# A change to a kernel

A Trainium2 kernel in Tile. Each change is traced through the code before it is run; then its result is given, and at the end why.

## The inputs

From the reference program:

~~~python
D_MODEL = 1024
BATCH = 1
SEQ = 512
DEPTH = 2
MEM_LEN = 256
N_MIXERS = 3
HEAD_DIM = 64
N_MIX_HEADS = 12
MIX_WIDTH = N_MIX_HEADS * HEAD_DIM
N_MEM_HEADS = 4
MEM_WIDTH = N_MEM_HEADS * HEAD_DIM
OUT_WIDTH = MIX_WIDTH + MEM_WIDTH
Q_BLOCK = 128
MLA_Q_RANK = 256
MLA_KV_RANK = 128
MLA_NOPE_DIM = 64
MLA_ROPE_DIM = 32
MLA_QK_DIM = MLA_NOPE_DIM + MLA_ROPE_DIM
MLA_V_DIM = 64
ROPE_THETA = 10000.0
MOBA_BLOCK = 256
MOBA_TOPK = 3
D_FF = 2816
CONV_WIDTH = 3
EPS = 1e-6
POS_OFFSET_MAX = 1024
FOX_IN = 3 * MIX_WIDTH + N_MIX_HEADS + MEM_WIDTH
MLA_IN = MLA_Q_RANK + MLA_KV_RANK + MLA_ROPE_DIM + MEM_WIDTH
MOBA_IN = 3 * MIX_WIDTH + MEM_WIDTH
DEPTH_2 = 1
ATTN_WIDTH = D_MODEL // 2
N_Q_HEADS = ATTN_WIDTH // HEAD_DIM
N_KV_HEADS = N_Q_HEADS // 4
Q_PER_KV = N_Q_HEADS // N_KV_HEADS
WINDOW = 128
BLOCK = 128
CONV_CH = D_MODEL // 4
CONV_WIDTH_2 = 31
MEM_WIDTH_2 = D_MODEL // 4
N_MEM_HEADS_2 = MEM_WIDTH_2 // HEAD_DIM
MIX_WIDTH_2 = ATTN_WIDTH + CONV_CH + MEM_WIDTH_2
def setup_inputs(seed=0):
    out = dict(first_inputs(seed))
    for name, value in second_inputs(seed + 1).items():
        if name != "x":
            out[name + "_2"] = value
    return out
def setup_inputs(seed=0):
    import zlib
    import numpy as np
    out = dict(_drawn_inputs(seed))
    spreads = {}
    factors = {'mem_norm': 8.0,
     'mem_q_gain': 8.0,
     'mem_k_gain': 8.0,
     'fox_q_gain': 4.802,
     'fox_k_gain': 4.248,
     'mla_qa_norm': 8.0,
     'mla_kva_norm': 5.012,
     'mla_q_gain': 8.0,
     'mla_k_gain': 8.0,
     'ffn_conv_b': 5.217,
     'g_ffn1_2': 3.58,
     'g_mix_2': 3.976,
     'g_q_2': 8.0,
     'g_k_2': 8.0,
     'sinks_2': 200.0,
     'b_dw_2': 33.816,
     'g_conv_ln_2': 30.685,
     'b_conv_ln_2': 64.0,
     'g_mem_2': 8.0,
     'g_mq_2': 8.0,
     'g_mk_2': 8.0,
     'g_ffn2_2': 3.858}
    for name, (base, spread) in spreads.items():
        noise = np.random.default_rng([zlib.crc32(name.encode()), seed]).standard_normal(out[name].shape)
        drawn = base * np.exp(spread * noise) if base else spread * noise
        out[name] = jnp.asarray(drawn.astype(out[name].dtype))
    for name, factor in factors.items():
        out[name] = (out[name] * factor).astype(out[name].dtype)
    return out
~~~

## The kernel

This version passes the check below. Parts that the changes do not touch are left out, as marked.

~~~python
import concourse.bass as bass
import concourse.tile as tile
from concourse import mybir
F = mybir.dt.float32
R = mybir.dt.float32r
BF = mybir.dt.bfloat16
I32 = mybir.dt.int32
AF = mybir.ActivationFunctionType
ALU = mybir.AluOpType
AX = mybir.AxisListType
P = 128
S = 512
NT = S // P
D = 1024
KT = D // P
# ... lines 16 to 24 left out
for _n in ("norm_mix0", "norm_ffn0", "norm_mix1", "norm_ffn1", "mem_norm",
           "g_ffn1", "g_mix", "g_mem", "g_ffn2"):
    _pc(_n, KT)
# ... lines 28 to 46 left out
_cc("sel64", 2)
# ... lines 48 to 50 left out
NRES = sum(v[1] for v in _CCOLS.values())
# ... lines 52 to 56 left out
def setup(tc, k, a, pools):
    nc = tc.nc
    k.nc, k.tc, k.a = nc, tc, a
    k.cp, k.wp, k.ps = pools
    k.par = k.cp.tile([P, NPAR], F, name="par")
    k.con = k.cp.tile([P, NRES], F, name="con")
    xt = [k.cp.tile([P, 2, S], F, name=f"xT{i}") for i in range(KT // 2)]
    k.xT2, k.xT = xt, [xt[i // 2][:, i % 2] for i in range(KT)]
    k.xH = [k.cp.tile([P, S], R, name=f"xgH{i}") for i in range(KT)]
    k.xL = [k.cp.tile([P, S], R, name=f"xgL{i}") for i in range(KT)]
# ... lines 67 to 75 left out
    k.memv = k.cp.tile([P, 2, 2, 4, 64], R, name="memv")
    k.wn = 0
    k.pool_weights = False
    nc.scalar.dma_start(k.par, a["par"])
    nc.vector.memset(k.eps, EPS)
    nc.vector.memset(k.one, 1.0)
# ... lines 82 to 97 stand in the diff
    return k.par[:, o + j:o + j + (n or w)]
def con(k, name):
    o, w = _CCOLS[name]
    return k.con[:, o:o + w]
def phase_con(k, pool, name):
    o, w = _CCOLS[name]
    t = pool.tile([P, w], F, tag="c_" + name, name="c_" + name, bufs=1)
    k.nc.scalar.dma_start(t, k.a["con"][:, o:o + w])
    return t
def weights(k, ap, nk, w=P, pool=None):
# ... lines 108 to 111 left out
    if pool is None:
# ... lines 113 to 119 left out
    eng = nc.gpsimd if k.pool_weights else nc.vector
# ... lines 121 to 126 left out
def fm_steps(k, ps, chunks, xh, xl, n=S):
    nc = k.nc
    tot = sum(c[1] for c in chunks)
    kk = 0
    for ap, nk in chunks:
        wh, wl = weights(k, ap, nk)
        for j in range(nk):
            s, e = kk == 0, kk == tot - 1
            nc.tensor.matmul(ps[:, :n], wh[:, j], xh[kk], start=s, stop=False)
            nc.tensor.matmul(ps[:, :n], wh[:, j], xl[kk], start=False, stop=False)
            nc.tensor.matmul(ps[:, :n], wl[:, j], xh[kk], start=False, stop=e)
            kk += 1
            yield 0.65
def fm(k, ps, chunks, xh, xl, n=S):
    run(fm_steps(k, ps, chunks, xh, xl, n))
def run(steps):
    for _ in steps:
        pass
def chain(*streams):
    for s in streams:
        yield from s
def take(gen, cost):
    while cost > 0:
        c = next(gen, None)
        if c is None:
            return
        cost -= c
        yield c
def merge(*streams):
    live = [[0.0, w, g] for g, w in streams if g is not None]
    while live:
        cur = min(live, key=lambda s: s[0] / s[1])
        try:
            cur[0] += next(cur[2]) or 0.3
        except StopIteration:
            live.remove(cur)
def psum(k, tag, name, shape=(P, S), dt=F):
    bufs = {"acc": 2, "st": 1, "sc": 2, "tp": 2, "av": 1}[tag]
    return k.ps.tile(list(shape), dt, tag=tag, name=name, bufs=bufs)
def tmp(k, pool, nm, dt=F):
    return pool.tile([P, S], dt, tag="t", name=nm, bufs=k.tb)
def rsqrt(k, pool, out, ms, nm, shape):
    nc = k.nc
    if shape[-1] > 64:
        y, z = (tmp(k, pool, nm + c)[:, :shape[-1]] for c in "yz")
    else:
        y, z = (pool.tile(list(shape), F, tag=f"rs{c}{shape[-1]}", name=nm + c, bufs=2) for c in "yz")
    np_ = shape[0]
    nc.scalar.activation(y, ms, AF.Ln, bias=k.eps[:np_])
    nc.scalar.activation(y, y, AF.Exp, scale=-0.5)
    nc.vector.scalar_tensor_tensor(z, y, -0.5, y, op0=ALU.mult, op1=ALU.mult)
    nc.vector.scalar_tensor_tensor(z, ms, EPS, z, op0=ALU.add, op1=ALU.mult)
    nc.vector.scalar_tensor_tensor(out, z, 1.5, y, op0=ALU.add, op1=ALU.mult)
class Norm:
# ... lines 181 to 187 stand in the diff
        nc.vector.scalar_tensor_tensor(k.xL[i], k.xT[i], g, k.xH[i].bitcast(F),
                                       op0=ALU.mult, op1=ALU.subtract)
        if i == 0:
            nc.scalar.activation(self.ss, k.xT[i], AF.Square)
# ... lines 192 to 198 stand in the diff
        nc.tensor.matmul(ps, con(k, "ones1024"), self.ss, start=True, stop=True)
        rsqrt(k, pool, k.rbc, ps, self.nm, [P, S])
        if tok:
            pt = psum(k, "st", self.nm + "rt", (P, NT, P))
            for t in range(NT):
                nc.tensor.transpose(pt[:, t, :], k.rbc[:, t * P:(t + 1) * P], k.ident)
            nc.vector.tensor_copy(k.rT, pt[:, :, 0])
            nc.vector.tensor_mul(k.r2T, k.rT, k.rT)
def residual(k, pool, w, chunks_of, xh, xl, half, norm, out=None):
    nc = k.nc
    for f in range(KT):
        ps = psum(k, "acc", f"{w}o{f}")
        fm(k, ps, chunks_of(f), xh, xl)
        if half:
            nc.vector.scalar_tensor_tensor(k.xT[f], ps, 0.5, k.xT[f], op0=ALU.mult, op1=ALU.add)
        else:
            nc.vector.tensor_add(k.xT[f], ps, k.xT[f])
        if norm is not None:
            norm.feed(f, pool)
        if out is not None:
            nc.scalar.dma_start(out[:, f, :], k.xT[f])
class Output:
    def __init__(self, k, pool, nm, w, order, oh, ol, early):
        self.k, self.pool, self.nm, self.w, self.order = k, pool, nm, w, order
        self.oh, self.ol, self.early = oh, ol, early
    def part(self, f, lo, hi):
        k = self.k
        ps = psum(k, "acc", f"{self.nm}{lo}_{f}")
        ks = self.order[lo:hi]
        yield from fm_steps(k, ps, [(self.w[f, :, lo:hi], hi - lo)],
                            [self.oh[j] for j in ks], [self.ol[j] for j in ks])
        k.nc.vector.tensor_add(k.xT[f], ps, k.xT[f])
    def first(self):
        for f in range(KT):
            yield from self.part(f, 0, self.early)
            yield 0.1
    def second(self, norm):
        for f in range(KT):
            run(self.part(f, self.early, KT))
            if norm is not None:
                norm.feed(f, self.pool)
# ... lines 240 to 243 left out
def ffn_conv(k, pool, l, up, down, norm, mid=None):
# ... lines 245 to 247 left out
    for i in range(FT):
        cv = []
        for h in range(2):
            f = h * FT + i
            ps = psum(k, "acc", f"u{l}_{f}")
            fm(k, ps, [(up[f], KT)], k.xH, k.xL)
            u = tmp(k, pool, f"us{l}_{f}")
            nc.vector.tensor_mul(u, ps, k.rbc)
            c = tmp(k, pool, f"cv{l}_{f}")
            cw = lambda t: par(k, f"cw{l}", 3 * f + t, 1)
            nc.scalar.activation(c, u, AF.Identity, bias=par(k, f"cb{l}", f, 1), scale=cw(2))
            nc.vector.scalar_tensor_tensor(c[:, 1:], u[:, :S - 1], cw(1), c[:, 1:],
                                           op0=ALU.mult, op1=ALU.add)
            nc.vector.scalar_tensor_tensor(c[:, 2:], u[:, :S - 2], cw(0), c[:, 2:],
                                           op0=ALU.mult, op1=ALU.add)
            cv.append(c)
# ... lines 264 to 266 left out
    if mid is not None:
        mid()
    residual(k, pool, f"d{l}", down_chunks(down), hH, hL, False, norm)
def swiglu(k, pool, l, gate, up, down, norm, out=None, mid=None):
# ... lines 271 to 273 left out
    for i in range(FT):
        pg = psum(k, "acc", f"g{l}_{i}")
        fm(k, pg, [(gate[i], KT)], k.xH, k.xL)
        g = tmp(k, pool, f"gs{l}_{i}")
# ... lines 278 to 280 left out
        pu = psum(k, "acc", f"u{l}_{i}")
        fm(k, pu, [(up[i], KT)], k.xH, k.xL)
        c = tmp(k, pool, f"hc{l}_{i}")
        nc.vector.tensor_mul(c, pu, g)
        split(k, hH[i], hL[i], c)
    if mid is not None:
        mid()
    residual(k, pool, f"d{l}", down_chunks(down), hH, hL, True, norm, out)
def scores(k, sc, qh, ql, kh, kl, last=True):
    nc = k.nc
    nc.tensor.matmul(sc, qh, kh, start=True, stop=False)
    nc.tensor.matmul(sc, qh, kl, start=False, stop=False)
    nc.tensor.matmul(sc, ql, kh, start=False, stop=last)
def mask(k, sc, m):
    k.nc.tensor.matmul(sc, k.identb, m, start=False, stop=True)
def halves(k, pool, av, o, row, nm):
    nc = k.nc
    oth = 64 - row
    t = tmp(k, pool, nm)
    nc.scalar.copy(t[row:row + 64], av[oth:oth + 64])
    nc.vector.tensor_add(o[row:row + 64], av[row:row + 64], t[row:row + 64])
def pv(k, av, vt, ph, pl, spans):
    nc = k.nc
    for n, (j, lo, hi) in enumerate(spans):
        nc.tensor.matmul(av[:, lo:hi], vt(j), ph(j, lo, hi), start=n == 0, stop=False)
        nc.tensor.matmul(av[:, lo:hi], vt(j), pl(j, lo, hi), start=False,
                         stop=n == len(spans) - 1)
class Causal:
    FRONT, BACK = 2.6, 2.6
    def __init__(self, k, pool, nm, qk, vt, o, row, extra=None, scale=None, done=None):
        self.k, self.pool, self.nm, self.qk, self.vt = k, pool, nm, qk, vt
        self.o, self.row, self.extra, self.scale, self.done = o, row, extra, scale, done
    def e_at(self, i):
        return i * (i + 1) // 2 * P
    def front(self):
        k, pool, nm, nc = self.k, self.pool, self.nm, self.k.nc
        qh, ql, kh, kl = self.qk()
        scale = self.scale() if self.scale else None
        self.e = pool.tile([P, k.ew * P], F, tag="e", name=nm + "e", bufs=2)
        for i in range(NT):
            n = (i + 1) * P
            sl = slice(i * P, n)
            sc = psum(k, "sc", f"{nm}s{i}")
            scores(k, sc[:, :n], qh[:, sl], ql[:, sl], kh[:, :n], kl[:, :n], last=False)
            if self.extra is not None:
                self.extra(sc[:, :n], sl, n)
            mask(k, sc[:, sl], k.causb)
            yield 0.1 + 0.17 * n / P
            sm = pool.tile([P, 4], F, tag="sm", name=f"{nm}m{i}", bufs=4)
            e = self.e[:, self.e_at(i):self.e_at(i) + n]
            nc.vector.tensor_reduce(sm[:, 0:1], sc[:, :n], axis=AX.X, op=ALU.max, negate=True)
            if scale is None:
                nc.scalar.activation(e, sc[:, :n], AF.Exp, bias=sm[:, 0:1], accum_out=sm[:, 1:2])
            else:
                rr = scale(i)
                nc.vector.tensor_mul(sm[:, 2:3], sm[:, 0:1], rr)
                nc.scalar.activation(e, sc[:, :n], AF.Exp, bias=sm[:, 2:3], scale=rr,
# ... lines 338 to 344 stand in the diff
        for hf in range(2):
            pth = pool.tile([P, NT, 256], R, tag="pth", name=f"{nm}ph{hf}", bufs=2)
            ptl = pool.tile([P, NT, 256], R, tag="ptl", name=f"{nm}pl{hf}", bufs=2)
            for i in (2 * hf, 2 * hf + 1):
                ol = slice((i % 2) * P, (i % 2 + 1) * P)
# ... lines 350 to 365 left out
def token_stats(k, st, sq, sel, start=True, stop=True, rows=P):
    for t in range(NT):
        k.nc.tensor.matmul(st[:, t, :], sq[:rows, t * P:(t + 1) * P], sel, start=start, stop=stop)
def rr_small(k, pool, st, n, nm, out):
    nc = k.nc
    v = pool.tile([P, NT, n], F, tag=f"v{n}", name=nm + "v", bufs=2)
    nc.vector.tensor_tensor(v, st, k.r2T.unsqueeze(2).broadcast_to([P, NT, n]), op=ALU.mult)
    rsqrt(k, pool, out, v, nm, [P, NT, n])
    nc.vector.tensor_tensor(out, out, k.rT.unsqueeze(2).broadcast_to([P, NT, n]), op=ALU.mult)
def bc_rows(k, pool, rr, nm, groups):
    nc = k.nc
    ng = groups.stop - groups.start
    ex = tmp(k, pool, nm + "ex").rearrange("p (t g f) -> p t g f", t=NT, g=ng)
    nc.scalar.copy(ex, rr[:, :, groups].unsqueeze(3).broadcast_to([P, NT, ng, P // ng]))
    ps = psum(k, "st", nm + "bc")
# ... lines 381 to 390 left out
        for t, ps in enumerate(outs):
# ... lines 392 to 406 left out
def memory_kv(k, pool, m, memT, w_k, w_v, g, kn, v2, tiles):
    nc = k.nc
    xm, mh, ml = [], [], []
    while len(xm) < KT:
        i = len(xm)
        t = tiles(f"xm{m}_{i}", F)
        n = t.shape[1]
        nc.sync.dma_start(t, memT[:, i:i + n])
        th, tl = tiles(f"mh{m}_{i}", R), tiles(f"ml{m}_{i}", R)
        for j in range(n):
# ... lines 417 to 424 stand in the diff
        gi = par(k, g, i, 1)
        nc.scalar.activation(mh[i], xm[i], AF.Copy, scale=gi)
        nc.vector.scalar_tensor_tensor(ml[i], xm[i], gi, mh[i].bitcast(F),
                                       op0=ALU.mult, op1=ALU.subtract)
        if i == 0:
            nc.scalar.activation(ss, xm[i], AF.Square)
        else:
            q = tmp(k, pool, f"msq{m}_{i}")[:, :ML]
            nc.scalar.activation(q, xm[i], AF.Square)
            nc.gpsimd.tensor_add(ss, ss, q)
        yield 0.1
    ps = psum(k, "st", f"mms{m}")
    nc.tensor.matmul(ps[:, :ML], con(k, "ones1024"), ss, start=True, stop=True)
    rm = pool.tile([P, ML], F, tag="mrm", name=f"mr{m}", bufs=1)
    rsqrt(k, pool, rm, ps[:, :ML], f"mr{m}", [P, ML])
    yield 0.5
    pt = psum(k, "st", f"mrt{m}", (P, 2, P))
    for t in range(2):
        nc.tensor.transpose(pt[:, t, :], rm[:, t * P:(t + 1) * P], k.ident)
    rt = pool.tile([P, 2], F, tag="mrt", name=f"mrts{m}", bufs=1)
# ... lines 445 to 451 stand in the diff
        nc.vector.tensor_mul(u, pk[:, :ML], rm)
        q = tmp(k, pool, f"muq{m}_{t}")[:, :ML]
        nc.scalar.activation(q, u, AF.Square)
        yield 0.2
        p2 = psum(k, "st", f"mks{m}_{t}")
        nc.tensor.matmul(p2[:, :ML], blk, q, start=True, stop=True)
        rk = tmp(k, pool, f"mrk{m}_{t}")[:, :ML]
# ... lines 459 to 465 stand in the diff
    for t in range(2):
        vs = tmp(k, pool, f"mvs{m}_{t}")[:, :256]
        nc.scalar.activation(vs, pv_[:, t], AF.Copy, scale=rt[:, t:t + 1])
        v_split(k, pool, vs, v2[:, t], 2, f"mv{m}_{t}")
        yield 0.1
def gain_pair(k, pool, a, b, scale, nm):
    g = pool.tile([P, 1], F, tag="gp" + nm, name="gp" + nm, bufs=1)
    k.nc.vector.scalar_tensor_tensor(g, par(k, a), scale, par(k, b), op0=ALU.mult, op1=ALU.mult)
    return g
def scaled_split(k, hi, lo, src, g):
    nc = k.nc
    nc.scalar.activation(hi, src, AF.Copy, scale=g)
    nc.vector.scalar_tensor_tensor(lo, src, g, hi.bitcast(F), op0=ALU.mult, op1=ALU.subtract)
def memory_keys(k, pool, l, kn, g, bufs=2):
    h = pool.tile([P, 2, ML], R, tag="kh", name=f"mkh{l}", bufs=bufs)
    lo = pool.tile([P, 2, ML], R, tag="kl", name=f"mkl{l}", bufs=bufs)
    scaled_split(k, h, lo, kn, g)
    return h, lo
class TwoBlock:
    FRONT, BACK = 2.0, 1.8
    def softmax(self, pairs, blocks, msk=None):
        k, pool, nm, nc = self.k, self.pool, self.nm, self.k.nc
# ... lines 488 to 490 left out
        for u, (rows, rr, sink) in enumerate(pairs):
            sm = pool.tile([P, 12], F, tag="sm2", name=f"{nm}m{u}", bufs=4)
            sc = psum(k, "sc", f"{nm}s{u}", (P, 2, 256))[:, :, :n]
            for h, (qh, ql, kh, kl) in enumerate(rows):
                scores(k, sc[:, h], qh, ql, kh, kl, last=msk is None)
                if msk is not None:
                    mask(k, sc[:, h], msk)
                yield 0.4
            m = sm[:, 2:4]
            nc.vector.tensor_reduce(sm[:, 0:2], sc, axis=AX.X, op=ALU.max, negate=True)
            nc.vector.tensor_mul(m, sm[:, 0:2], rr)
            if sink is not None:
                nc.vector.tensor_tensor(m, m, sink[1], op=ALU.min)
            for h in range(2):
                nc.scalar.activation(ev[:, 2 * u + h, :n], sc[:, h], AF.Exp, bias=m[:, h:h + 1],
                                     scale=rr[:, h:h + 1], accum_out=sm[:, 4 + h:5 + h])
            yield 0.1
            if sink is not None:
                nc.vector.tensor_add(sm[:, 6:8], m, sink[0])
                nc.scalar.activation(sm[:, 6:8], sm[:, 6:8], AF.Exp)
                nc.vector.tensor_add(sm[:, 4:6], sm[:, 4:6], sm[:, 6:8])
# ... lines 512 to 518 stand in the diff
        for u in range(2):
            tp = psum(k, "tp", f"{nm}t{u}", (P, 2, 2, P))
            for h in range(2):
                for b in range(blocks):
                    nc.tensor.transpose(tp[:, h, b, :], ev[:, 2 * u + h, b * P:(b + 1) * P], k.ident)
            yield 0.44
            hi, lo = dst(u)
# ... lines 526 to 538 stand in the diff
            qh, ql = self.tiles(t)
# ... lines 540 to 560 stand in the diff
            r = slice(64 * h, 64 * h + 64)
            rows = [(qh[r, sl], ql[r, sl], kh[r, t], kl[r, t])
                    for sl in (slice(i * P, (i + 1) * P) for i in (i0, i0 + 1))]
            pairs.append((rows, rr[:, i0:i0 + 2, 2 * t + h], None))
        yield from self.softmax(pairs, 2)
    def back(self):
        k, pool, nm, nc, t = self.k, self.pool, self.nm, self.k.nc, self.t
        pth = pool.tile([P, 2, 2, 256], R, tag="pth", name=nm + "ph", bufs=2)
        ptl = pool.tile([P, 2, 2, 256], R, tag="ptl", name=nm + "pl", bufs=2)
        yield from self.turn(2, lambda u: [z[:, u].rearrange("p b (i q) -> p i b q", i=2)
# ... lines 571 to 578 left out
        x, y = tmp(k, pool, nm + "x")[:, :256], tmp(k, pool, nm + "y")[:, :256]
# ... lines 580 to 585 left out
def pipeline(jobs, background):
    for n in range(-1, len(jobs)):
        s = []
        if n >= 0:
            s.append((jobs[n].back(), jobs[n].BACK))
        if n + 1 < len(jobs):
            s.append((jobs[n + 1].front(), jobs[n + 1].FRONT))
        s += background.get(n, [])
        merge(*s)
def out_tiles(pool, l, n=KT):
# ... lines 596 to 599 left out
class Lazy:
    def __init__(self, pool, nm, bufs):
        self.pool, self.nm, self.bufs, self.t = pool, nm, bufs, {}
    def __setitem__(self, i, t):
        self.t[i] = t
    def __getitem__(self, i):
        if i not in self.t:
# ... lines 607 to 613 stand in the diff
    MV = pool.tile([P, 4, S], BF, name="foxmv")
    nc.gpsimd.memset(ST, 1.0)
    nc.gpsimd.memset(MV, 1.0)
    Vs = {}
    z = pool.tile([P, NT, NH], F, name="foxz")
    za = pool.tile([P, NT, NH], F, name="foxza")
    gk = gain_pair(k, pool, "fox_q", "fox_k", 0.125, "fox")
    def vgroup(g):
        ncol = 256 + (NH if g == 0 else 0)
        w = a["fox_v0"] if g == 0 else a["fox_v12"][g - 1]
        V = [pool.tile([P, 2, 4, 64], R, tag="r", name=f"foxv{g}_{t}", bufs=20) for t in range(NT)]
        Vs[g] = V
        if g == 0:
            outs = [psum(k, ("acc", "acc", "tp", "tp")[t], f"fv{g}_{t}")[:, :ncol]
                    for t in range(NT)]
            ks = (3, 3, 2)
        else:
            two = [psum(k, "acc", f"fv{g}_{t}", (P, 2, 256)) for t in range(2)]
            outs = [two[t // 2][:, t % 2] for t in range(NT)]
            ks = (4, 4)
        at = [sum(ks[:j]) for j in range(len(ks))]
        yield from v_tokens(k, k.xH, k.xL, [(w[:, j:j + n], n) for j, n in zip(at, ks)], outs, ncol,
                            share=1 if g == 0 else 2)
        for t, ps in enumerate(outs):
            vs = tmp(k, pool, f"fvs{g}_{t}")[:, :256]
            nc.scalar.activation(vs, ps[:, :256], AF.Copy, scale=k.rT[:, t:t + 1])
            v_split(k, pool, vs, V[t], 2, f"fv{g}_{t}")
            if g == 0:
                nc.vector.scalar_tensor_tensor(z[:, t], ps[:, 256:256 + NH], k.rT[:, t:t + 1],
                                               par(k, "b_f"), op0=ALU.mult, op1=ALU.add)
            yield 0.1
    def decay():
        nc.scalar.activation(za, z, AF.Abs)
        nc.scalar.activation(za, za, AF.Exp, scale=-1.0)
        nc.scalar.activation(za, za, AF.Ln, bias=k.one)
        nc.vector.scalar_tensor_tensor(z, z, 0.0, za, op0=ALU.min, op1=ALU.subtract)
        ps = psum(k, "st", "cum")
        tri = tmp(k, pool, "trif")
        nc.gpsimd.memset(tri, 1.0)
        nc.scalar.dma_start(tri[:, :P], a["con"][:, _CCOLS["tri"][0]:_CCOLS["tri"][0] + P])
        yield 0.1
        for s in range(NT):
            nc.tensor.matmul(ps[:NH, s * P:], z[:, s, :], tri[:, :S - s * P],
                             start=s == 0, stop=s == NT - 1)
            yield 0.6
        c = tmp(k, pool, "cumr")[:NH]
        cb = pool.tile([NH, 2, 3, S], BF, tag="pth", name="cumb", bufs=2)
        nc.vector.tensor_copy(c, ps[:NH])
        for j in range(3):
            nc.vector.tensor_copy(cb[:, 0, j], c)
            if j < 2:
                nc.vector.tensor_sub(c, c, cb[:, 0, j])
        nc.vector.tensor_scalar(cb[:, 1], cb[:, 0], -1.0, None, op0=ALU.mult)
        for b in range(3):
            for j in range(3):
                o = 32 * b + j
                nc.sync.dma_start(ST[o + 3:o + 4], cb[b::3, 0, j])
                nc.sync.dma_start(MV[o:o + 1], cb[b::3, 1, j])
    qk = {}
    def pair(p):
        st = psum(k, "st", f"fst{p}", (P, NT, 4))
        us = []
        for n, w in ((0, a["fox_k"]), (1, a["fox_q"])):
            ps = psum(k, "acc", f"fqk{p}_{n}")
            yield from fm_steps(k, ps, [(w[p], KT)], k.xH, k.xL)
            u = pool.tile([P, S], F, tag="uq", name=f"fu{p}_{n}", bufs=2)
            sq = tmp(k, pool, f"fsq{p}_{n}")
            nc.scalar.copy(u, ps)
            nc.scalar.activation(sq, ps, AF.Square)
            yield 0.1
            for tt in range(NT):
                nc.tensor.matmul(st[:, tt, 2 * n:2 * n + 2], sq[:, tt * P:(tt + 1) * P],
                                 con(k, "sel64"), start=True, stop=True)
            yield 0.9
            us.append(u)
        rr = pool.tile([P, NT, 4], F, tag="rr", name=f"frr{p}", bufs=2)
        rr_small(k, pool, st, 4, f"frr{p}", rr)
        hl = []
        for n in range(2):
            bc = bc_rows(k, pool, rr, f"fbc{p}_{n}", slice(2 * n, 2 * n + 2))
            if n == 0:
                nc.vector.scalar_tensor_tensor(us[n], bc, gk, us[n], op0=ALU.mult, op1=ALU.mult)
            else:
                nc.vector.tensor_mul(us[n], bc, us[n])
            t = "kq"[n]
            h = pool.tile([P, S], R, tag=t + "h", name=f"f{t}h{p}", bufs=2)
            lo = pool.tile([P, S], R, tag=t + "l", name=f"f{t}l{p}", bufs=2)
            split(k, h, lo, us[n])
            hl.append((h, lo))
            yield 0.5
        qk[p] = hl[1] + hl[0]
    def head(hd):
        p, h = divmod(hd, 2)
        r = slice(64 * h, 64 * h + 64)
        def extra(sc, sl, n):
            b = slice(32 * (hd % 3), 32 * (hd % 3) + 6)
            nc.tensor.matmul(sc, ST[b, hd // 3, sl], MV[b, hd // 3, :n], start=False, stop=False)
        def o():
            if h == 0:
                os_[p] = pool.tile([P, S], F, tag="o", name=f"fo{p}", bufs=1)
            return os_[p]
        return Causal(k, pool, f"f{hd}", lambda: [z[r] for z in qk[p]],
                      lambda j: Vs[p // 2][j][:, p % 2, 2 * h:2 * h + 2, :].rearrange("p a b -> p (a b)"),
# ... lines 717 to 747 stand in the diff
    f, ph = fr[:, col:col + 1], fr[:, col + 1:col + 2]
    inv = 0.15915494309189535
    magic = 12582912.0
    ang = tmp(k, pool, nm + "a")
    q = tmp(k, pool, nm + "q")
    nc.vector.tensor_scalar(ang, pos, f, None, op0=ALU.mult)
    nc.vector.tensor_scalar(q, ang, inv, ph, op0=ALU.mult, op1=ALU.add)
    nc.vector.tensor_scalar(q, q, magic, None, op0=ALU.add)
    nc.vector.tensor_scalar(q, q, magic, None, op0=ALU.subtract)
    for c in (6.28125, 0.0019350051879882812, 3.019915981956753e-07):
        nc.vector.scalar_tensor_tensor(ang, q, -c, ang, op0=ALU.mult, op1=ALU.add)
    pi2 = pool.tile([P, 1], F, tag="pi2", name=nm + "p", bufs=1)
    nc.vector.tensor_scalar(pi2, ph, 6.283185307179586, None, op0=ALU.mult)
# ... lines 761 to 763 left out
def load_pos(k, pool, ap, nm):
    nc = k.nc
    pi = tmp(k, pool, nm + "i", I32)
    pf = tmp(k, pool, nm + "f")
# ... lines 768 to 770 left out
def tables(k, pool, ph):
    m = ph == "mix2"
    pf = load_pos(k, pool, k.a["pos2" if m else "pos1"], ph + "p")
    for i in range(2):
        sin_table(k, pool, pf, 4 * m + 2 * i, f"{ph}t{i}", k.tab[i])
def logs(k):
    k.tc.keep_in_program_order(k.nc.scalar.preload_act_table_set("natural_log_exp_and_others"))
def mla(k, pool, a, norm):
# ... lines 779 to 781 left out
    gk = gain_pair(k, pool, "mla_q", "mla_k", 96.0 ** -0.5, "mla")
# ... lines 783 to 786 left out
    def proj(i, nm):
        ps = psum(k, "acc", nm)
        fm(k, ps, [(a["mla_in"][i], KT)], k.xH, k.xL)
        return ps
    ones128, ones256 = phase_con(k, pool, "ones128"), phase_con(k, pool, "ones256")
    def latent(tiles, ones, g, nm):
        ss = psum(k, "st", nm + "ss")
        for n, i in enumerate(tiles):
            ps = proj(i, f"lp{i}")
            lat[i] = pool.tile([P, S], F, tag="uq", name=f"lat{i}", bufs=2)
            nc.vector.tensor_mul(lat[i], ps, k.rbc)
            sq = tmp(k, pool, f"lsq{i}")
            nc.scalar.activation(sq, lat[i], AF.Square)
            nc.tensor.matmul(ss, ones, sq, start=n == 0, stop=n == len(tiles) - 1)
        rl = tmp(k, pool, nm + "rl")
        rsqrt(k, pool, rl, ss, nm, [P, S])
        for n, i in enumerate(tiles):
            nc.vector.scalar_tensor_tensor(lat[i], lat[i], par(k, g, n, 1), rl,
                                           op0=ALU.mult, op1=ALU.mult)
            split(k, latH[i], latL[i], lat[i])
    latent([2], ones128, "mla_kva", "kva")
    ps = proj(3, "krp")
    t1 = tmp(k, pool, "krt")
    nc.vector.tensor_mul(t1, ps, k.rbc)
    nc.vector.tensor_mul(t1, t1, tk)
    t2 = tmp(k, pool, "krt2")
    nc.vector.tensor_copy(t2[64:128], t1[0:64])
    nc.vector.tensor_add(kr[64:128], t1[64:128], t2[64:128])
    krq = tmp(k, pool, "krq")
# ... lines 816 to 818 left out
    st = psum(k, "st", "kst", (P, NT, 2))
    for tt in range(NT):
        nc.tensor.matmul(st[:, tt, :], krq[64:128, tt * P:(tt + 1) * P],
                         con(k, "one96")[64:128], start=True, stop=True)
    nc.vector.tensor_copy(kst, st)
    g1 = gain_pair(k, pool, "memq1", "memk1", 0.125, "m1")
    mem_keys = memory_keys(k, pool, 1, k.memk, g1)
    mq = MemQueries(k, pool, 1, lambda t, ps: fm_steps(k, ps, [(a["mla_in"][4 + t], KT)], k.xH, k.xL))
    run(mq.steps())
    wkh, wkl_ = weights(k, a["mla_kup"], 6, pool=pool)
    vtiles = (k.xH + k.xL)[:12]
    V = lambda t, p: vtiles[3 * t + p // 2].rearrange("p (a b c) -> p a b c", a=2, b=4)[:, p % 2]
    def values():
        wv, wvl = weights(k, a["mla_vup"], 3, 256)
        for t in range(NT):
            sl = slice(t * P, (t + 1) * P)
            for g in range(3):
                ps = psum(k, "acc", f"vup{t}_{g}")
# ... lines 837 to 845 left out
    def keys(p):
        ps = psum(k, "acc", f"kup{p}")
# ... lines 848 to 853 left out
        sq = tmp(k, pool, f"ksq{p}")
# ... lines 855 to 867 left out
    def prep(h):
# ... lines 869 to 872 left out
        ps = psum(k, "acc", f"qup{h}")
# ... lines 874 to 884 left out
        sq = tmp(k, pool, f"lqs{h}")
        nc.scalar.activation(sq[:96], ps[:96], AF.Square)
        qh = pool.tile([P, S], R, tag="qh", name=f"lqh{h}", bufs=2)
        ql = pool.tile([P, S], R, tag="ql", name=f"lql{h}", bufs=2)
# ... lines 889 to 897 left out
        kh = pool.tile([P, S], R, tag="kh", name=f"lkh{h}", bufs=2)
        kl = pool.tile([P, S], R, tag="kl", name=f"lkl{h}", bufs=2)
        split(k, kh, kl, kt)
        sp = psum(k, "st", f"lst{h}", (P, NT, 2))
# ... lines 902 to 920 left out
    bg = {0: [(values(), 4.5)]}
# ... lines 922 to 924 left out
    o1 = out.first()
# ... lines 926 to 929 left out
class Window(TwoBlock):
    def __init__(self, k, pool, i, g, hl, rrs, kk, V, nsink, o):
        self.k, self.pool, self.nm, self.i, self.g = k, pool, f"w{i}_{g}", i, g
        self.hl, self.rrs, self.kk, self.V, self.nsink, self.o = hl, rrs, kk, V, nsink, o
        self.b0 = max(i - 1, 0)
        self.nb = i - self.b0 + 1
    def front(self):
# ... lines 937 to 939 left out
        for h in range(2):
            r = slice(64 * h, 64 * h + 64)
            kh, kl = self.kk[int(h != g)]
# ... lines 943 to 949 left out
        k, pool, nm, nc, g, nb = self.k, self.pool, self.nm, self.k.nc, self.g, self.nb
# ... lines 951 to 969 left out
def mix2(k, pool, a, norm, mem):
# ... lines 971 to 977 left out
    def proj(i, ps):
        return fm_steps(k, ps, [(w_in[i], KT)], k.xH, k.xL)
    ys, us = {}, {}
    def glu(c):
        ps = psum(k, "acc", f"cg{c}")
# ... lines 983 to 986 left out
        nc.scalar.activation(g, g, AF.Exp, scale=-1.0)
# ... lines 988 to 990 left out
        ps = psum(k, "acc", f"ca{c}")
# ... lines 992 to 995 left out
    def taps(c):
        u = us[c]
        y = ys[c] = pool.tile([P, S], F, tag="cy", name=f"cy{c}", bufs=2)
        nc.scalar.activation(y, u, AF.Identity, bias=par(k, "b_dw", c, 1),
                             scale=par(k, "w_dw", 31 * c + 30, 1))
# ... lines 1001 to 1043 left out
    def wproj(i, gain, nm):
        ps = psum(k, "acc", nm)
        yield from proj(i, ps)
        u = pool.tile([P, S], F, tag="wu", name=nm + "u", bufs=1)
        nc.scalar.activation(u, ps, AF.Copy, scale=par(k, gain))
        sq = tmp(k, pool, nm + "q")
        nc.scalar.activation(sq, ps, AF.Square)
        yield 0.1
        st = psum(k, "st", nm + "st", (P, NT, 2))
        token_stats(k, st, sq, con(k, "sel64"))
        yield 0.9
        rr = pool.tile([P, NT, 2], F, name=nm + "rr")
        rr_small(k, pool, st, 2, nm, rr)
        return u, rr
    V = pool.tile([P, NT, 1, 4, 64], R, name="wV")
    def values():
        ps = psum(k, "acc", "wv")
        yield from proj(5, ps)
        vf = tmp(k, pool, "wvf")
# ... lines 1063 to 1068 left out
        vt = tmp(k, pool, "wvtok")
# ... lines 1070 to 1075 left out
    def keys():
        u, rr = yield from wproj(4, "swa_k", "wk")
        bc = bc_rows(k, pool, rr, "wbc", slice(0, 2))
        nc.vector.tensor_mul(u, bc, u)
        yield 0.45
        kk.append((yield from roped(u, "wk")))
        kk.append([ring(f"wks{n}") for n in range(2)])
# ... lines 1083 to 1085 left out
    def queries(j):
        u, rr = yield from wproj(j, "swa_q", f"wq{j}")
        nc.vector.tensor_scalar(rrs[:, :, :, j], rr, 0.125, None, op0=ALU.mult)
        hl.append((yield from roped(u, f"wq{j}")))
    nsink = pool.tile([P, 8], F, name="nsink")
    nc.vector.tensor_scalar(nsink, par(k, "sinks"), -1.0, None, op0=ALU.mult)
# ... lines 1092 to 1103 left out
    mq = MemQueries(k, pool, 2, lambda t, ps: proj(10 + t, ps), query_tiles)
    first = chain(glu(0), mq.steps())
    if mem is not None:
        merge((mem(pool, lambda nm, dt: ring(nm, dt).rearrange("p (a b) -> p a b", a=2)), 16.0),
              (first, 22.0))
    else:
        run(first)
    mkeys = memory_keys(k, pool, 2, k.memk, g2, 1)
    jobs = [MemHalf(k, pool, 2, t, hf, mq, mkeys, k.memv,
# ... lines 1113 to 1115 left out
    rest = chain(glu(1), values(), keys(), *[queries(j) for j in range(4)])
    conv = chain(taps(0), taps(1))
    out = Output(k, pool, "w2", a["w_out2"], OUT2_ORDER, oH, oL, 5)
    o1 = out.first()
    bg = {n: [(take(rest, 9.6), 9.6), (take(conv, 2.3), 2.3)] for n in range(-1, 7)}
    for n in range(3, 7):
        bg[n] = [(take(rest, 3.6 if n < 6 else 99), 3.6), (take(conv, 3.0), 3)]
    bg[7] = [(chain(conv, conv_norm()), 4.0)]
    for n in range(8, 12):
        bg[n] = [(take(o1, 6.6 if n < 11 else 99), 6.6)]
    pipeline(jobs, bg)
    out.second(norm)
PHASES = ("fox", "ffn0", "mla", "ffn1", "sw1", "mix2", "sw2")
GAINS = {"fox": "norm_mix0", "ffn0": "norm_ffn0", "mla": "norm_mix1", "ffn1": "norm_ffn1",
         "sw1": "g_ffn1", "mix2": "g_mix", "sw2": "g_ffn2"}
TEMPS = {"fox": 6, "ffn0": 8, "mla": 6, "ffn1": 8, "sw1": 8, "mix2": 6, "sw2": 8}
def body(tc, a, phases=PHASES):
    nc = tc.nc
    k = K()
    with tc.tile_pool(name="cp", bufs=1) as cp, tc.tile_pool(name="wp", bufs=1) as wp, \
            tc.tile_pool(name="ps", bufs=1, space=bass.MemoryType.PSUM) as ps:
        setup(tc, k, a, (cp, wp, ps))
        norm = None
        tabs = None
        for n, ph in enumerate(phases):
            last = n == len(phases) - 1
            out = a["out"] if last else None
            m = "2" if ph == "mix2" else ""
# ... lines 1144 to 1158 stand in the diff
            after = phases[n + 1] if not last else None
            if after in ("mla", "mix2") or (n == 0 and ph in ("mla", "mix2")):
                tabs = tc.tile_pool(name="tab" + ph, bufs=1, reuse_waits="tile")
# ... lines 1162 to 1183 stand in the diff
                    mla(k, pool, a, nxt)
                elif ph == "ffn1":
                    ffn_conv(k, pool, 1, a["up1"], a["down1"], nxt, mid)
                elif ph == "sw1":
                    swiglu(k, pool, 2, a["gate2"], a["upp2"], a["down2"], nxt, out, mid)
                elif ph == "mix2":
                    mix2(k, pool, a, nxt, mem)
                elif ph == "sw2":
                    swiglu(k, pool, 3, a["gate3"], a["upp3"], a["down3"], nxt, out, mid)
            if tabs is not None and ph in ("mla", "mix2"):
                tabs.__exit__(None, None, None)
                tabs = None
            norm = nxt
        if phases[-1] not in ("sw1", "sw2"):
            for i in range(KT):
                nc.sync.dma_start(a["out"][:, i, :], k.xT[i])
def _constants():
# ... lines 1201 to 1218 left out
    put("sel64", (r[:, None] // 64 == np.arange(2)[None, :]) / 64.0)
# ... lines 1220 to 1246 left out
def layout(i):
# ... lines 1248 to 1250 left out
    def tiles(w):
        kk, ff = w.shape
        return np.ascontiguousarray(w.reshape(kk // P, P, ff // P, P).transpose(2, 1, 0, 3))
    def tok(w):
# ... lines 1255 to 1259 left out
    o["memT"] = feat(i["mem"][0])
# ... lines 1261 to 1303 left out
    o["fox_mq"] = tiles(w[:, 2316:])
# ... lines 1305 to 1347 left out
~~~

## The check

Each version is built for the chip and then run in the instruction-level simulator with its race detector on. The run must end, and the outputs must be finite and agree with the reference within bounds. A version can fail by a data race, a semaphore race, a deadlock, NaN or inf, wrong values, a read of memory that it has not written, or a refusal by the build. The simulator fills memory that was never written with NaN and refuses most reads of bytes that still belong to an earlier tile. Tile gives a tile its slot at its first write; tiles of one tag take their slots in the order in which the code first writes them, while other ready work may be reordered; a deadlock over slots is found when the kernel is built.

## Change 1, to the kernel above

~~~diff
--- before.py
+++ after.py
@@ -82,16 +82,16 @@
     k.ident = con(k, "ident")
 def load_consts(k):
     k.nc.sync.dma_start(k.con, k.a["con"][:, :NRES])
-def load_masks(k):
+def load_masks(k, pool=None):
     nc = k.nc
     with k.tc.tile_pool(name="set", bufs=1, reuse_waits="tile") as sp:
-        msk = sp.tile([P, 3 * P], F, name="msk")
+        msk = sp.tile([P, 3 * P], F, name="msk") if pool is None else tmp(k, pool, "msk")[:, :3 * P]
         nc.sync.dma_start(msk, k.a["masks"])
         nc.vector.tensor_copy(k.causb, msk[:, 0:P])
         nc.vector.tensor_copy(k.bandb, msk[:, P:])
         nc.vector.tensor_copy(k.identb, k.ident)
-def load_x(k):
-    for i in range(KT // 2):
+def load_x(k, i=None):
+    for i in range(KT // 2) if i is None else [i]:
         k.nc.sync.dma_start(k.xT2[i], k.a["xT"][:, 2 * i:2 * i + 2, :])
 def par(k, name, j=0, n=None):
     o, w = _PCOLS[name]
@@ -181,7 +181,7 @@
     def __init__(self, k, g, nm):
         self.k, self.g, self.nm = k, g, nm
         self.ss = k.cp.tile([P, S], F, tag="ss", name=nm + "ss", bufs=1)
-    def feed(self, i, pool):
+    def feed(self, i, pool, adder=None):
         k, nc = self.k, self.k.nc
         g = par(k, self.g, i, 1)
         nc.scalar.activation(k.xH[i], k.xT[i], AF.Copy, scale=g)
@@ -192,7 +192,7 @@
         else:
             q = tmp(k, pool, f"{self.nm}sq{i}")
             nc.scalar.activation(q, k.xT[i], AF.Square)
-            nc.vector.tensor_add(self.ss, self.ss, q)
+            (adder or nc.vector).tensor_add(self.ss, self.ss, q)
     def finish(self, pool, tok=False):
         k, nc = self.k, self.k.nc
         ps = psum(k, "st", self.nm + "ms")
@@ -338,7 +338,10 @@
                                      accum_out=sm[:, 1:2])
             yield 0.1
             nc.vector.reciprocal(sm[:, 3:4], sm[:, 1:2])
-            nc.vector.tensor_scalar(e, e, sm[:, 3:4], None, op0=ALU.mult)
+            if k.act_norm:
+                nc.scalar.activation(e, e, AF.Copy, scale=sm[:, 3:4])
+            else:
+                nc.vector.tensor_scalar(e, e, sm[:, 3:4], None, op0=ALU.mult)
     def back(self):
         k, pool, nm, nc = self.k, self.pool, self.nm, self.k.nc
         av = psum(k, "av", nm + "av")
@@ -417,8 +420,6 @@
             xm.append(t[:, j])
             mh.append(th[:, j])
             ml.append(tl[:, j])
-    if m == 0:
-        load_consts(k)
     blk = phase_con(k, pool, "blk64")
     ss = tmp(k, pool, f"mss{m}")[:, :ML]
     for i in range(KT):
@@ -445,7 +446,7 @@
     nc.vector.tensor_copy(rt, pt[:, :, 0])
     yield 0.2
     for t in range(2):
-        pk = psum(k, "acc", f"mk{m}_{t}")
+        pk = psum(k, "sc", f"mk{m}_{t}")
         for c in fm_steps(k, pk, [(w_k[t], KT)], mh, ml, n=ML):
             yield c / 2
         u = tmp(k, pool, f"mu{m}_{t}")[:, :ML]
@@ -459,7 +460,7 @@
         rsqrt(k, pool, rk, p2[:, :ML], f"mrk{m}_{t}", [P, ML])
         nc.vector.tensor_mul(kn[:, t], u, rk)
         yield 0.5
-    pv_ = psum(k, "acc", f"mv{m}", (P, 2, 256))
+    pv_ = psum(k, "sc", f"mv{m}", (P, 2, 256))
     for c in v_tokens(k, mh, ml, [(w_v[:, 0:4], 4), (w_v[:, 4:8], 4)],
                       [pv_[:, t] for t in range(2)], 256, share=2):
         yield c
@@ -512,7 +513,10 @@
             nc.vector.reciprocal(sm[:, 8:10], sm[:, 4:6])
             for h in range(2):
                 e = ev[:, 2 * u + h, :n]
-                nc.vector.tensor_scalar(e, e, sm[:, 8 + h:9 + h], None, op0=ALU.mult)
+                if k.act_norm:
+                    nc.scalar.activation(e, e, AF.Copy, scale=sm[:, 8 + h:9 + h])
+                else:
+                    nc.vector.tensor_scalar(e, e, sm[:, 8 + h:9 + h], None, op0=ALU.mult)
     def turn(self, blocks, dst):
         k, nm, nc = self.k, self.nm, self.k.nc
         ev = self.e[:, :1024].rearrange("p (r n) -> p r n", r=4)
@@ -526,13 +530,14 @@
             nc.scalar.copy(hi, tp[:, :, :blocks, :])
             nc.vector.tensor_sub(lo, tp[:, :, :blocks, :], hi)
 class MemQueries:
-    def __init__(self, k, pool, l, proj, tiles=None):
+    def __init__(self, k, pool, l, proj, tiles=None, norm=True):
+        self.norm = norm
         self.k, self.pool, self.l, self.proj, self.qs = k, pool, l, proj, []
         self.tiles = tiles or (lambda t: [pool.tile([P, S], R, tag="q" + c, name=f"mq{c}{l}_{t}", bufs=2)
                                           for c in "hl"])
     def steps(self):
         k, pool, l, nc = self.k, self.pool, self.l, self.k.nc
-        st = psum(k, "st", f"mst{l}", (P, NT, 4))
+        self.rr = pool.tile([P, NT, 4], F, tag="mrr", name=f"mrr{l}", bufs=1)
         for t in range(2):
             ps = psum(k, "acc", f"mq{l}_{t}")
             yield from self.proj(t, ps)
@@ -540,21 +545,23 @@
             sq = tmp(k, pool, f"mqs{l}_{t}")
             nc.scalar.activation(sq, ps, AF.Square)
             split(k, qh, ql, ps)
+            self.qs.append((qh, ql, sq))
             yield 0.1
-            for tt in range(NT):
-                nc.tensor.matmul(st[:, tt, 2 * t:2 * t + 2], sq[:, tt * P:(tt + 1) * P],
-                                 con(k, "sel64"), start=True, stop=True)
-            self.qs.append((qh, ql))
-            yield 0.9
-        self.rr = pool.tile([P, NT, 4], F, tag="mrr", name=f"mrr{l}", bufs=1)
-        rr_small(k, pool, st, 4, f"mrr{l}", self.rr)
+            if self.norm:
+                yield from self.scale(t)
+    def scale(self, t):
+        k, l = self.k, self.l
+        st = psum(k, "st", f"mst{l}_{t}", (P, NT, 2))
+        token_stats(k, st, self.qs[t][2], con(k, "sel64"))
+        rr_small(k, self.pool, st, 2, f"mrr{l}_{t}", self.rr[:, :, 2 * t:2 * t + 2])
+        yield 0.9
 class MemHalf(TwoBlock):
     def __init__(self, k, pool, l, t, hf, queries, keys, v2, oh, ol):
         self.k, self.pool, self.nm = k, pool, f"m{l}_{t}_{hf}"
         self.t, self.hf, self.queries, self.keys, self.v2, self.oh, self.ol = (
             t, hf, queries, keys, v2, oh, ol)
     def front(self):
-        t, (qh, ql), (kh, kl), rr = self.t, self.queries.qs[self.t], self.keys, self.queries.rr
+        t, (qh, ql, _), (kh, kl), rr = self.t, self.queries.qs[self.t], self.keys, self.queries.rr
         i0 = 2 * self.hf
         pairs = []
         for h in range(2):
@@ -607,7 +614,7 @@
             self.t[i] = self.pool.tile([P, S], R, tag="r", name=f"{self.nm}{i}",
                                        bufs=self.bufs)
         return self.t[i]
-def fox(k, pool, a, norm):
+def fox(k, pool, a, norm, mem, norm0, begin):
     nc = k.nc
     oH, oL = Lazy(pool, "oH0_", 20), Lazy(pool, "oL0_", 20)
     ST = pool.tile([P, 4, S], BF, name="foxst")
@@ -717,31 +724,30 @@
                       o, 64 * h, extra, None,
                       (lambda: split(k, oH[p], oL[p], os_[p])) if h else None)
     os_ = {}
+    mq = MemQueries(k, pool, 0, lambda t, ps: fm_steps(k, ps, [(a["fox_mq"][t], KT)], k.xH, k.xL), norm=False)
+    mqs = mq.steps()
+    first = chain(mqs, mq.scale(0), mq.scale(1), vgroup(0))
+    if begin is not None:
+        for _ in range(2):
+            load_x(k, _)
+        merge((begin(pool), 9.0), (take(mqs, 9.0), 9.0))
+    norm0.finish(pool, tok=True)
+    merge((mem(pool, lambda nm, dt: pool.tile([P, S], dt, tag="r", name=nm, bufs=20)
+               .rearrange("p (a b) -> p a b", a=2)), 16.0), (first, 14.0))
     g0 = gain_pair(k, pool, "memq0", "memk0", 0.125, "m0")
-    mq = MemQueries(k, pool, 0, lambda t, ps: fm_steps(k, ps, [(a["fox_mq"][t], KT)], k.xH, k.xL))
-    run(mq.steps())
     keys = memory_keys(k, pool, 0, k.memk, g0)
     jobs = [MemHalf(k, pool, 0, t, hf, mq, keys, k.memv,
                     lambda t=t: oH[6 + t], lambda t=t: oL[6 + t])
             for t in range(2) for hf in range(2)] + [head(h) for h in range(NH)]
-    bg = FOXBG(vgroup, decay, pair)
     out = Output(k, pool, "w0", a["w_out0"], OUT_ORDER, oH, oL, 5)
     o1 = out.first()
-    for n in range(11, 16):
-        bg[n] = [(take(o1, 5.2 if n < 15 else 99), 5.2)]
+    more = chain(decay(), pair(0), pair(1), vgroup(1), pair(2), pair(3), vgroup(2), pair(4), pair(5))
+    bg = {n: [(take(more, FOXC if n < 11 else 99), FOXC)] for n in range(-1, 12)}
+    for n in range(12, 16):
+        bg[n] = [(take(o1, 6.6 if n < 15 else 99), 6.6)]
     pipeline(jobs, bg)
     out.second(norm)
-def FOXBG(vgroup, decay, pair):
-    bg = {}
-    bg[-1] = [(vgroup(0), 11.0)]
-    bg[0] = [(chain(decay(), pair(0)), 16.0)]
-    bg[3] = [(pair(1), 13.0)]
-    for p in range(2, 6):
-        n = 4 + 2 * p - 4
-        bg[n] = [(pair(p), 13.0)]
-        if p in (2, 4):
-            bg[n + 1] = [(vgroup(p // 2), 11.0)]
-    return bg
+FOXC = 9.0
 def sin_table(k, pool, pos, col, nm, out):
     nc = k.nc
     fr = con(k, "freq")
@@ -1144,15 +1150,17 @@
             def mem(pool, tiles, m=m):
                 return memory_kv(k, pool, int(m == "2"), a["memT" + m], a["mem_wk" + m],
                                  a["mem_wv" + m], "g_mem" if m else "mem_norm", k.memk, k.memv, tiles)
+            begin = None
             if n == 0:
-                if ph in ("fox", "mla"):
+                if ph == "mla":
                     k.tb = 7
                     logs(k)
+                    load_consts(k)
                     with tc.tile_pool(name="mem" + ph, bufs=1, reuse_waits="tile") as pool:
                         run(mem(pool, lambda nm, dt: pool.tile([P, 4, ML], dt, name=nm)))
                         load_x(k)
                         load_masks(k)
-                else:
+                elif ph != "fox":
                     load_consts(k)
                     load_x(k)
                     load_masks(k)
@@ -1162,22 +1170,36 @@
                 tp = tabs.__enter__()
                 k.tab = [tp.tile([P, S], F, name=f"tab{ph}{i}") for i in range(2)]
             k.tb = TEMPS[ph]
-            k.pool_weights = ph in ("mla", "mix2")
+            k.pool_weights = False
+            k.act_norm = ph in ("mla", "mix2")
             k.ew = 8 if ph == "mix2" else 10
             with tc.tile_pool(name="ph" + ph, bufs=1, reuse_waits="tile") as pool:
                 if n == 0:
                     norm = Norm(k, GAINS[ph], "n" + ph)
-                    for i in range(KT):
-                        norm.feed(i, pool)
+                    if ph == "fox":
+                        def begin(pool, norm=norm):
+                            for i in range(KT):
+                                if i in (1, 2):
+                                    load_x(k, i + 1)
+                                if i == 3:
+                                    load_consts(k)
+                                if i == 5:
+                                    load_masks(k, pool)
+                                norm.feed(i, pool, nc.gpsimd)
+                                yield 1.2
+                    else:
+                        for i in range(KT):
+                            norm.feed(i, pool)
                     if ph in ("mla", "mix2"):
                         tables(k, pool, ph)
                 if ph in ("fox", "mla", "mix2"):
                     logs(k)
-                norm.finish(pool, tok=ph in ("fox", "mla", "mix2"))
+                if ph != "fox":
+                    norm.finish(pool, tok=ph in ("mla", "mix2"))
                 nxt = None if last else Norm(k, GAINS[after], "n" + after)
                 mid = (lambda p=pool, f=after: tables(k, p, f)) if after in ("mla", "mix2") else None
                 if ph == "fox":
-                    fox(k, pool, a, nxt)
+                    fox(k, pool, a, nxt, mem, norm, begin)
                 elif ph == "ffn0":
                     ffn_conv(k, pool, 0, a["up0"], a["down0"], nxt, mid)
                 elif ph == "mla":
~~~

### Trace

1. The hunks, in order.
- `load_masks` can take its stage from `tmp` (tag "t"); `load_x` takes an index.
- `Norm.feed` takes an adder for `self.ss`.
- `Causal` and `TwoBlock` normalise `e` on the scalar engine under `k.act_norm`.
- `memory_kv` loses `load_consts`; `pk` and `pv_` move from PSUM tag "acc" to "sc".
- `MemQueries` keeps `sq` in `qs`; the statistics move to `scale(t)`, with a "st" tile of (P, NT, 2) and slices of `self.rr`.
- `fox` takes `mem`, `norm0`, `begin`, and merges them; the background table is rebuilt with `FOXC`.
- `body` defines `begin`, clears `pool_weights`, sets `act_norm`, and leaves the fox finish to `fox`.

2. `load_masks` in fox. The stage is `tmp(...)[:, :3 * P]`, 384 of 512 float columns. The DMA fills all 384, and the copies read `0:P` and `P:`. `k.identb` copies `k.ident`, which is `con`; `load_consts` is emitted at i == 3 and `load_masks` at i == 5. The writer precedes its reader, so this closes.

3. `load_x` in fox. Calls 0 and 1 come before the merge and fill `xT[0..3]`. At i = 1 pair 2 is loaded (`xT[4]`, `xT[5]`), at i = 2 pair 3 (`xT[6]`, `xT[7]`). `feed(4)` and `feed(6)` come after these. Trips 0, 4 and 7 all find `xT[i]` written.

4. `feed` with `nc.gpsimd`. The operands are `self.ss` and a temporary `q`, both SBUF. The Trainium skill's PSUM page bars GpSimd only from PSUM, so the operands' memory does not forbid the add. Tile supplies the cross-engine waits.

5. `act_norm`. `e` and `sm[:, 3:4]` are both SBUF float32, with the scale a [P, 1] operand. The reciprocal is written just above. `k.act_norm` is set before any phase function runs. Closed.

6. PSUM. "acc" 2, "st" 1, "sc" 2, "tp" 2, "av" 1 give 8 one-bank tiles, unchanged. `pk` is [P, 512] float32, 2048 bytes, and `pv_` is 2 × 256 float32, also 2048 bytes. Each fits one bank. `scale` writes `st[:, t, :]`, each of four groups being two columns with a single matmul of `start=True, stop=True`. No group accumulates across matmuls, so clearing the bank's bits loses nothing.

7. `MemQueries`. `front` unpacks three values, and `steps` appends three. With `norm=True`, `scale(t)` runs after `qs.append`. With `norm=False`, `chain(mqs, mq.scale(0), mq.scale(1), vgroup(0))` runs them after the queries. `rr` slices 0:2 and 2:4 cover its four columns. `rr_small` needs `k.rT` and `k.r2T`, from `norm0.finish(pool, tok=True)`, emitted before `first` starts. Can `take(mqs, 9.0)` reach a scale? No: with `norm=False`, `steps` contains none.

8. Held temporaries. `sq0` and `sq1` stay in tag "t" (6 slots in fox) until `scale`, and `mss0` is held too. At most two of these are held together, leaving four for passing temporaries such as `msq` and the y, z pair. A dependency cycle does not follow from the printed lines.

9. The opening merge: `merge((begin(pool), 9.0), (take(mqs, 9.0), 9.0))`. `merge` resumes the stream with the least spent/weight, ties going to the first. The weights are equal, so raw cost decides. `begin` costs 1.2 per `norm.feed(i)`. `mqs` costs 0.65 per chunk through `yield 0.65` in `fm_steps`. Does chunk kk always follow `feed(kk)`, the writer of `xH[kk]` and `xL[kk]`?
- begin 0, mqs 0: `feed(0)`; begin 1.2.
- mqs 0: chunk 0 reads `xH[0]`, `xL[0]`; mqs 0.65.
- 0.65 < 1.2: mqs runs again. Chunk 1 issues `nc.tensor.matmul(ps[:, :n], wh[:, j], xh[kk], ...)` with kk = 1; mqs 1.3.
- 1.2 < 1.3: `feed(1)`; begin 2.4.

So `xH[1]` and `xL[1]` are read in code before their writer is traced.

10. Later trips of that merge. mqs 1.3: chunk 2 (1.95); chunk 3 (2.6). Then `feed(2)` (3.6). Chunk 4 (3.25), chunk 5 (3.9). `feed(3)` (4.8). Chunk 6 (4.55), chunk 7 (5.2). Then `feed(4)`. Chunk 7 has read `xH[7]` with only `feed(0..3)` emitted. The lead grows to four tiles.

11. Might something else have filled `xH[1]`? `k.xH` is made in `setup` from pool "cp", with no write there among the printed lines. Fox is the first phase (`n == 0`), and no `norm.feed` loop precedes it, since the fox branch only defines `begin`. In the old code all eight feeds preceded `mq.steps()`. Could Tile reorder the matmul behind the later activation? Tile's dependencies follow traced order: the matmul comes first, so the later activation is a write-after-read against it. No wait carries new data into the matmul. Lines 67 to 75 and 108 to 126 are left out; `weights` is called as an ordinary function before the first chunk and adds no yield.

12. The second merge. `mem` has its own tiles from tag "r"; `first` finishes the remaining query chunks with every feed done. `begin` is exhausted by its own merge. `bg` keys -1 to 11 drain `more`, with 99 at n = 11, and keys 12 to 15 drain `o1`. `vgroup(0)` is traced before any head uses `Vs[0]`. No second fault is established here.

13. Weighing. The merge's numbers are fixed Python arithmetic, so the early reads occur on every schedule and in the first query projection. Seven of the eight chunks read tiles that have not been written. The tile has no first write at that point, so an unwritten-memory read is the expected report. A build complaint or a cycle over the slot (the reader traced before the allocating write) is a lesser possibility, and NaN would be the downstream form. The forecast is a read of never-written memory.

Verdict before the run: it reads memory that it has not written, or goes out of bounds (chance of passing: 4 in 100).

### Result

The version read memory that it had not written, or went out of bounds.

~~~text
RuntimeError: Attempt to read data for sbuf tensor xgH1_71 (id: 13) accessed memory that's uninitialized
~~~

## Trying a fix

Step 9 found this: `xgH1` in the message is `k.xH[1]`, read by chunk 1 before `feed(1)`. Begin's 1.2 per feed against 0.65 per chunk is the fault. Each feed must cost no more than a chunk, so its yield becomes 0.6.

~~~diff
--- before.py
+++ after.py
@@ -1187,5 +1187,5 @@
                                     load_masks(k, pool)
                                 norm.feed(i, pool, nc.gpsimd)
-                                yield 1.2
+                                yield 0.6
                     else:
                         for i in range(KT):
~~~

Before chunk j the two sums are 0.6j and 0.65j under equal weights, with the tie at j = 0 going to `begin`, so `feed(j)` is always traced first for j = 0 to 7. No tile or buffer count changes. The remaining risk is a second fault that the early stop hid; none follows from printed lines. Chance of passing: 86 in 100.

The patched version passed the check.

The passing run confirms the new order and shows no second fault; no chip ran it. It cures the fault and gives up nothing of the change. "must cost no more than a chunk" holds only at equal weights; a larger weight for `begin` would also do. "Before chunk j the two sums are 0.6j and 0.65j" is true before `feed(j)`; before chunk j `begin` stands at 0.6(j + 1). The order still hangs on `yield 0.65` in `fm_steps`.

## Why change 1 failed

The deciding rule is Tile's: dependencies follow traced order, so a matmul traced before the activation that fills its operand gets no wait for that data. `merge` compares only accumulated cost divided by weight and knows nothing of `xH[kk]` depending on `norm.feed(kk)`. Before the change, all eight feeds were traced ahead of `mq.steps()`, and that order alone protected these reads.

By the code a chip would be harmed too (not run): chunks 1 to 7 of the first projection would multiply whatever SBUF held, giving wrong memory queries.

The trace in hindsight. The forecast was right. Steps 9 and 10 decided it by running `merge` by hand, and the recount agrees with them. Step 11 ruled out an earlier writer among the printed lines, though lines 67 to 75 and 108 to 126 are left out; the message confirms it for the first tile read early. The result settles step 13's doubt: the program was built, so neither a build complaint nor a cycle over slots came first. Step 8 closed on no more than the absence of a visible cycle. The failing version's build settles that; the patched version, with the same tiles and buffer counts, built and ran to the end.

To carry over. When a change interleaves a producer generator with its consumer by cost, run the scheduler's arithmetic until the producer has written its last item and confirm that each item's write is traced before its read. Equal weights do not guarantee equal trip counts when the yielded costs differ.
